# A change to a kernel

A Trainium2 kernel in raw Bass. Each change is traced through the code before it is run; then its result is given, and at the end why.

## The inputs

From the reference program:

~~~python
D_MODEL = 1024
BATCH = 1
SEQ = 256
DEPTH = 2
GRID_W = 64
CTX_LEN = 256
N_EVEN = (DEPTH + 1) // 2
N_ODD = DEPTH // 2
D_FF = 4 * D_MODEL
NORM_EPS = 1e-6
NEG_INF = -1e30
FNET_GROUPS = 8
FNET_GROUP_W = 64
FNET_W = FNET_GROUPS * FNET_GROUP_W
SSD_HEAD_DIM = 64
SSD_HEADS = 24
SSD_GROUPS = 4
SSD_HPG = SSD_HEADS // SSD_GROUPS
SSD_STATE = 128
SSD_INNER = SSD_HEADS * SSD_HEAD_DIM
SSD_CONV_DIM = SSD_INNER + 2 * SSD_GROUPS * SSD_STATE
SSD_CONV_W = 5
SSD_CHUNK = 128
EVEN_IN = FNET_W + SSD_INNER + SSD_CONV_DIM + 2 * SSD_HEADS
EVEN_MIX = FNET_W + SSD_INNER
HEAD_DIM = 64
WIN_Q_HEADS = 8
WIN_KV_HEADS = 2
WIN_GQA = WIN_Q_HEADS // WIN_KV_HEADS
WIN_RADIUS = 128
WIN_BLOCK = 128
NA_HEADS = 8
NA_ROWS = 8
NA_COLS = 16
ODD_IN = (WIN_Q_HEADS + 2 * WIN_KV_HEADS) * HEAD_DIM + 3 * NA_HEADS * HEAD_DIM
ODD_MIX = (WIN_Q_HEADS + NA_HEADS) * HEAD_DIM
ROPE_THETA = 10000.0
kernel_name = "hybrid_fourier_ssd_window_na_prefix_trunk"
~~~

The reference program's inputs, by name, type and shape:

~~~text
x: float32 [1, 256, 1024]
c: float32 [1, 1024]
ctx: float32 [1, 256, 1024]
c_ctx: float32 [1024]
w_mod: float32 [2, 1024, 6144]
b_mod: float32 [2, 6144]
norm_mix_g: float32 [2, 1024]
norm_ff_g: float32 [2, 1024]
w_ff1: float32 [2, 1024, 4096]
w_ff2: float32 [2, 4096, 1024]
w_in_even: float32 [1, 1024, 4656]
conv_w: float32 [1, 5, 2560]
conv_b: float32 [1, 2560]
dt_bias: float32 [1, 2, 24]
a_log: float32 [1, 2, 24]
d_skip: float32 [1, 24]
ssd_norm_g: float32 [1, 1536]
w_out_even: float32 [1, 2048, 1024]
w_in_odd: float32 [1, 1024, 2304]
q_norm_win: float32 [1, 64]
k_norm_win: float32 [1, 64]
sink_win: float32 [1, 8]
q_norm_na: float32 [1, 64]
k_norm_na: float32 [1, 64]
rpb_na: float32 [1, 8, 15, 31]
w_out_odd: float32 [1, 1024, 1024]
~~~

## The kernel

This version passes the check below. Parts that the changes do not touch are left out, as marked.

~~~python
import math
from contextlib import ExitStack
import concourse.bass as bass
from concourse import mybir
import numpy as np
ALU = mybir.AluOpType
ACT = mybir.ActivationFunctionType
AX = mybir.AxisListType.X
F32 = mybir.dt.float32
F32R = mybir.dt.float32r
P = 128
D = 1024
SEQ = 256
CTX = 256
T = SEQ + CTX
NCH = T // P
KT = D // P
NMOD = 6 * KT
D_FF = 4 * D
EPS = 1e-6
NEG = -1e30
GRID_W = 64
FN_W = 512
FN_T = FN_W // P
G = 4
R = 6
HD = 64
GX = R * HD
XT = GX // P
NS = 128
NH = G * R
INNER = NH * HD
COL_Z = FN_W
COL_X = COL_Z + INNER
COL_B = COL_X + INNER
COL_C = COL_B + G * NS
COL_DT = COL_C + G * NS
CONV_T = (INNER + 2 * G * NS) // P
CONV_W = 5
PADW = SEQ + CONV_W - 1
RING = 4
BASE = 16512
AHEAD = 2
LEAD = 3
FF_CHUNKS = D_FF // D
QUADS = 4
MG0 = 3
MI0 = NMOD // (MG0 * QUADS)
NR0 = MG0 + 1
MU0 = NR0 * KT
MR0 = 3
MRH = 2 * MR0
HT = KT // 2
MG1 = FF_CHUNKS
MI1 = NMOD // (MG1 * QUADS)
MR1 = 4
MOD_WITH = (0, 1, 2, 4, 5, 7, 9, 11, 13, 14)
MOD_AFTER = (0, 2, 4, 5, 7, 8, 10, 11)
MOD_ROW, MOD_COL, MOD_ADD = 14, 15, 15
B_GEMM = (0, 1)
B_TR = 2
B_AUX = (3, 7)
B_SEG = 4
B_Y = 6
B_TOK = (4, 5, 6, 7)
X_BANKS = (3, 5, 6, 0, 1)
SCAN_F = (2, 3, 0, 1)
SCAN_B = (3, 2, 1, 0)
STATES = [("f", 2), ("b", 3), ("f", 3), ("b", 2), ("f", 0), ("b", 1)]
NQ = 16
NKH = 10
ODD_AT = {"qn": (768, SEQ), "kn": (1280, T), "qw": (0, SEQ), "kw": (512, T)}
ODD = [(kind, int(i), ODD_AT[kind][0] + P * int(i), ODD_AT[kind][1]) if kind != "v" else ("v", int(i), 640 if i == "0" else 1664 + P * int(i), T)
       for kind, i in (q.split(".") for q in ("v.0 kw.0 kn.0 kn.1 v.1 qw.0 qw.1 v.2 qw.2 qw.3 kn.2 qn.0 qn.1 kn.3 qn.2 qn.3 v.3 v.4").split())]
NORM_FF0, NORM_MIX1, NORM_FF1 = ("norm", 0, "ff"), ("norm", 1, "mix"), ("norm", 1, "ff")
LEADS = [NORM_FF0, NORM_MIX1, NORM_FF1]
LEAD_BANKS = (4, 5)
HOISTED = 3
HI_ON_ACT = (0, 1, 2, 4, 6)
MOD_AFTER_LEAD = (3, 4, 6, 7, 8, 9, 10, 11)
# ... lines 81 to 89 left out
    dftw = np.zeros((P, 2 * P))
# ... lines 91 to 95 left out
    dfts = np.zeros((P, 2, SEQ))
# ... lines 97 to 126 left out
ATTN = [(t, qt) for t in range(8) for qt in range(2)]
NORM0 = ("norm", 0, "mix")
PICK_W = 64
C0_A = 4 * P + PICK_W
C0_W = 6 * P + 2 * P + 2 * SEQ + PICK_W
EVEN_W = SEQ // 2 + 1
C1_W = 2 * SEQ + 4 * P + 2 * P
def script():
    s = [("vecs",)]
    pending, due = [], []
    def unit_done():
        for d in due:
            d[0] -= 1
        while due and due[0][0] <= 0:
            s.append(due.pop(0)[1])
    def mods(g, k):
        s.append(("mu", g, k))
        unit_done()
        if k == KT - 1:
            due.extend([[1, ("mrow", g)], [2, ("mcol", g)]])
    s.append(("xsq",))
    s += [("xin", f) for f in range(HT)]
    s += [("mu", 0, k) for k in (0, 1)] + [("xnt", f) for f in (0, 1)]
    s += [("mu", 0, k) for k in (2, 3, 4)] + [("xnt", f) for f in (2, 3)]
    s += [("mu", 0, k) for k in (5, 6, 7)] + [("wload", u) for u in range(2)]
    s += [("mrow", 0), ("xnt", 4), ("xnt", 5), ("mcol", 0), ("wsplit", 0), NORM0, ("xnt", 6), ("xnt", 7), ("xin", HT)]
    s += [("mu", 1, 0), ("mu", 1, 1), ("early", 0), ("mu", 1, 2), ("mu", 1, 3), ("early", 1), ("mu", 1, 4), ("mu", 1, 5),
          ("mu", 1, 6), ("mu", 1, 7), ("wload", 2), ("prime",), ("mrow", 1), ("early", 2), ("mcol", 1), ("early", 3), ("half",)]
    s += [("xin", f) for f in range(HT + 1, KT)]
    def gemm(kind, i):
        for t in pending:
            s.append(("silu" if ("taps", t) in s else "taps", t))
        s.append(("gemm", kind, i))
        pending[:] = [t for t in pending if ("silu", t) not in s]
        unit_done()
        if kind == "conv":
            pending.append(i)
    rest = [(j, k) for j in range(2, NR0) for k in range(KT)]
    dft = {2: [("dtraw",)], 3: [("dtcol",)], 4: [("dtcum",)], 5: [("arow",)], 6: [("dftw", 0)], 7: [("dfts", 0), ("dftw", 1)], 8: [("dfts", 1), ("dftw", 2)]}
    for n, (kind, t) in enumerate([("conv", t) for t in conv_tiles(0)] + [("fn", t) for t in range(FN_T)]):
        gemm(kind, t)
        for g, k in rest[MOD_WITH[n]:MOD_WITH[n + 1]]:
            mods(g, k)
        s.extend(dft.get(n, []))
    for g, k in rest[MOD_WITH[9]:]:
        mods(g, k)
    s += [("silu", t) for t in pending if ("taps", t) in s]
    pending[:] = [t for t in pending if ("silu", t) not in s]
    s += [("dfts", 2), ("dftw", 3), ("dfts", 3)]
    for g in range(G):
        zs = [("z", XT * g + i) for i in range(XT)]
        if g < G - 1:
            convs = [("conv", t) for t in conv_tiles(g + 1)]
            slots = convs + [None] * (5 - len(convs)) + zs
        else:
            slots = zs + [None] + [("outA", m) for m in range(4)]
        def slot(n):
            if slots[n]:
                gemm(*slots[n])
        def states(i, n):
            for d, ch in STATES[i:i + n]:
                s.append(("state", g, d, ch))
        def mixsplits(half, *tiles):
            if g == G - 1:
                s.extend(("mixsplit", half, f) for f in tiles)
        ch = SCAN_F
        if g == 0:
            s += [("toks", g, c_) for c_ in ch]
            s.append(("cb", g))
            s.append(("seg", g, "f", ch[0]))
        slot(0)
        states(0, 3)
        if g:
            s.append(("ysum", g - 1))
        states(3, 3)
        s.append(("seg", g, "b", ch[0]))
        mixsplits(0, 0)
        last = g == G - 1
        if last:
            s.extend(("xskip", g, i) for i in range(XT))
            s.append(("seg", g, "f", ch[1]))
        slot(1)
        if not last:
            s.extend(("xskip", g, i) for i in range(XT))
        if g:
            s.append(("ynorm", g - 1))
# ... lines 213 to 285 left out
def mlp_plan(layer, after=MOD_AFTER):
    g = [("ff1", m) for m in range(KT)] + [("ff2", m) for m in range(KT)]
    plan = []
    for n, q in enumerate(g):
        plan.append(q)
        if layer == 0 and n in after:
            plan.append(("mod", after.index(n)))
    return plan
def conv_tiles(g):
    return [12 + g, 16 + g] + [XT * g + i for i in range(XT)]
def trunk(nc, x, ctx, w_mod, vectors, w_ff1, w_ff2, w_in_even, w_dt, w_out_even, w_in_odd, rpb_na, w_out_odd,
          consts0, consts1, out):
    steps = script()
    def tile_of(w, t):
        return w[bass.ds(t, 1)].rearrange("t p k n -> (t p) k n")
    def mod_rows(layer, k, col, width):
        return w_mod[layer][P * k:P * k + P, bass.ds(col, width)]
    def source(kind, i):
        if kind == "fn":
            return tile_of(w_in_even, i)
        if kind == "z":
            return tile_of(w_in_even, COL_Z // P + i)
        if kind == "conv":
            return tile_of(w_in_even, COL_X // P + i)
        if kind in ("outA", "outB"):
            return tile_of(w_out_even, KT * (kind == "outB") + i)
        if kind == "outO":
            return tile_of(w_out_odd, i)
        return tile_of(w_in_odd, {o[:2]: o[2] for o in ODD}[(kind, i)] // P)
# ... lines 315 to 321 left out
    def job(key, bank, freed=None, filled=None, n=1):
        if not filled:
            in_full[bank] += n
        if not freed:
            in_free[bank] += n
        jobs[key] = (bank, in_full[bank] - n + 1)
        filled_by[key] = filled or (f"full{bank}", jobs[key][1])
        freed_by[key] = freed or (f"free{bank}", in_free[bank])
        free_before[key] = last.get(bank)
        last[bank] = freed_by[key]
    for st in steps:
# ... lines 333 to 370 left out
        elif k == "mlp":
# ... lines 372 to 376 left out
            if st[1] == 0:
                job(st + ("mrow",), B_AUX[1], filled=("mfull_done", MG1), freed=("row_done", NR0 + MG1))
                job(st + ("mcol",), B_TR, filled=("mcol_done", NR0 + MG1), freed=("modc_done", NR0 + MG1))
            consumed += [None] * (FF_CHUNKS * 2 * KT - 4) + [(f"full{b}", in_full[b] - i) for i in (1, 0) for b in B_GEMM]
# ... lines 381 to 389 left out
        elif k == "lead":
            j = LEADS.index(st[1])
            job(st, B_Y, filled=("shift_done", j + 1), freed=("cvec_done", j + 1))
            if st[1] != NORM_MIX1:
                for i, b in enumerate(B_GEMM):
                    job(st + (i,), LEAD_BANKS[i], filled=(f"full{b}", in_full[b] + 1), freed=("zr_done", 2 * j + i + 1))
        elif k == "norm":
            n_sq += 1
            n_var += 1
            job(st, B_AUX[0], freed=("var_done", n_var))
        elif k == "dtraw":
            job(st, B_AUX[0], freed=("dtrow_done", 1))
        elif k == "dtcol":
            job(st, B_AUX[0], freed=("dtv_done", 1))
        elif k == "arow":
            job(st, B_AUX[0], freed=("arow_done", 1))
        elif k == "dtcum":
            job(st, B_AUX[0], freed=("dtx_done", 2))
            job(st + ("tot",), B_AUX[0], freed=("dtx_done", 3))
        elif k == "dftw":
            for q in range(2):
                job(st + (q,), (B_AUX[0], B_Y)[q], freed=("vf_done", 2 * st[1] + q + 1))
        elif k == "dfts":
            n_mix += 1
            job(st, B_TR, freed=("mix_done", n_mix))
        elif k == "toks":
            job(st, (B_TR, B_Y)[nk % 2], freed=("xdt_done", nk))
        elif k == "ynorm":
            n_mix += XT
        elif k == "vtok":
            job(st, B_TR, freed=("vtok_done", nk))
        elif k == "ysum":
            n_var += 1
            job(st, B_TR, freed=("var_done", n_var))
        elif k == "state":
            job(st, (B_AUX + (B_Y,))[(nk - 1) % 3], freed=("ent_done", nk))
        elif k == "cb":
            job(st, B_AUX[0])
        elif k == "hstat":
            job(st, B_AUX[n_aux % 2], freed=("hv_done", nk))
            n_aux += 1
        elif k == "yoff":
            for i, (q, none) in enumerate((("f", SCAN_F[0]), ("b", SCAN_B[0]))):
                if st[2] != none:
                    job(st + (q,), B_SEG + i)
        elif k == "y":
            job(st, (B_Y, B_TR)[(nk - 1) % 2])
        elif k == "rot":
            job(st, B_Y)
        elif k == "dup":
            job(st, B_TR, freed=("kd_done", st[1] + 1))
# ... lines 441 to 457 left out
    with ExitStack() as stack:
        at = [BASE]
        assert BASE % 256 == 128
        def place(name, shape, dt=F32, offset=None):
            size = 4 * int(np.prod(shape[1:]))
            if offset is None:
                grain = 256 if size >= 1024 else 64
                at[0] += (at[0] % 64 and 64 - at[0] % 64) + (grain == 256) * ((BASE - at[0]) % 256 // 64 * 64)
                offset = at[0]
                at[0] += size
            assert offset + size <= 229344, (name, offset, size)
            return nc.alloc_sbuf_tensor_at(name, shape, dt, offset=offset)
# ... lines 470 to 536 left out
        wdt = place("wdt", [P, KT, 2 * NH], offset=o)
# ... lines 538 to 540 left out
        arow = place("arow", [2 * NH, T], offset=o + 6912)
# ... lines 542 to 569 left out
        dftw = c0[:, C0_A + 2 * P:C0_A + 4 * P]
        dfts = c0[:, C0_A + 4 * P:C0_W].rearrange("p (k l) -> p k l", k=2)
# ... lines 572 to 589 left out
        rows = nc.dram_tensor("acum_rows", (2 * G, NCH, R, P), F32, kind="Internal").ap()
        ps = stack.enter_context(nc.psum_tensor("ps", [P, 8, 512], F32))
        sem = lambda n: stack.enter_context(nc.semaphore(n))
# ... lines 593 to 606 left out
        S = {n: sem(n) for n in names}
# ... lines 608 to 615 left out
        def signalled(what):
            return S[what] if what in S else (bank_full if what[:4] == "full" else bank_free)[int(what[-1])]
        def filled(key):
            what, n = filled_by[key]
            return signalled(what), n
        def emptied(key):
            what, n = free_before[key]
            return signalled(what), n
        def filling(key):
            return bank_full[jobs[key][0]]
        def ledger():
            counts, last_result = {}, []
            def signal(s_):
                counts[s_] = counts.get(s_, 0) + 1
                last_result[:] = [s_, counts[s_]]
                return s_
            def freeing(key):
                what, n = freed_by[key]
                last_result[:] = [signalled(what), n]
                return signalled(what)
            def latest():
                return tuple(last_result)
            return signal, freeing, latest, counts
        def operands(st):
            if st[1] in ("outA", "outB"):
                half = int(st[1] == "outB")
                return mix_hi[half], mix_lo[half]
            return a_hi, a_lo
        odd_tokens = {o[:2]: o[3] for o in ODD}
        def tokens(st):
            return odd_tokens.get(st[1:], SEQ if st[1] == "outO" else T)
# ... lines 647 to 678 left out
        def step_used(st, f):
            if f < KT - 1:
                return pair_used, (KT - 1) * LEADS.index(st) + f + 1
            return lead_full[st][1]
        reader = {("norm", 0, "ff"): ("gemm", "outA", KT - 1),
                  ("norm", 1, "mix"): ("mlp", 0), "attn": ("gemm", "v", 4), ("norm", 1, "ff"): ("gemm", "outO", KT - 1)}
        def readers(st):
            r = reader.get(st)
            if r and r[0] == "mlp":
                return [(bank_full[b], jobs[r + (b,)][1] - 1 + FF_CHUNKS * KT) for b in B_GEMM]
            return [filled(r)] if r else []
        def entering(d, ch):
            i = scans[d].index(ch) - 1
            return None if i < 0 else i
        def y_jobs(g, ch):
            return [q for q in [("y", g, ch), ("yoff", g, ch, "f"), ("yoff", g, ch, "b")] if q in jobs]
        def st_S(i, par):
            return ("S", i, par)
        def exponential_done(i, par):
            if ATTN[i][0] < 4:
                return exp_done, i + 1
            what, n = freed_by[st_S(i, par)]
            return signalled(what), n
        def decay_tile(c):
            return eys[3] if c == 14 else eys[c % 3]
        def head_col(st):
            return NH * dirs[st[2]] + R * st[1]
        def rms_of(st):
            if st[0] == "norm":
                return None
            return nt[:, qk_n[st[1:]] % 2, 0:odd_tokens[st[1:]]]
        def ktile(kind, i):
            if kind[0] == "q":
                return qT[:, i + 4 * (kind == "qn"), :]
            return kT[:, i + (kind == "kn"), :]
        def slot_free(u):
            what, n = consumed[u - RING]
            return signalled(what), n
        def loop_slot_free(st, n):
            k, back = (n - RING, 0) if n >= RING else (n - RING + 2 * KT, 1)
            b, first = jobs[st + (B_GEMM[k % 2],)]
            return bank_full[b], first + k // 2 - back * KT, KT
        def moving_rows(w_, u, half):
            return w_[:, u % RING, 4 * half:4 * half + 4, :].rearrange("p k n -> p (k n)")
# ... lines 723 to 725 left out
        def _(sp):
            def load(u, src):
                if u >= RING:
                    sp.wait_ge(*slot_free(u))
                sp.dma_start(raw[:, u % RING, :, :], src).then_inc(raw_in[u % RING], 16)
            def fetch(n):
                j, kk = n // KT, n % KT
                if j < 2:
                    if n >= MRH:
                        sp.wait_ge(mu_used, n - MRH + 1)
                    src = mod_rows(0, kk, 0, 2 * D).rearrange("p (a c) -> p a c", a=2)[:, :, 4 * P * j:4 * P * j + 4 * P]
                    sp.dma_start(mhalf[:, n % MRH, :, :], src).then_inc(modh_in[n % MRH], 16)
                    return
                m = n - 2 * KT
                sp.wait_ge(mu_used, n - MR0 + 1 if m >= MR0 else 2 * KT)
                sp.dma_start(mring[:, m % MR0, :], mod_rows(0, kk, QUADS * MI0 * P * (j - 1), QUADS * MI0 * P)).then_inc(mod_in[m % MR0], 16)
            def fetch_rows(c):
                g, ch = seg_l[2 * c][1], seg_l[2 * c][3]
                for di in range(2):
                    sp.dma_start(decay_tile(c)[:, di, :, :], rows[G * di + g, ch:ch + 1, :, :].broadcast_to([P, R, P])).then_inc(rows_in[c % 3][di], 16)
            for st in steps:
                if st == ("arow",):
                    sp.wait_ge(arow_done, 1)
                    for dg in range(2 * G):
                        sp.dma_start(rows[dg].rearrange("c r l -> r c l"), arow[R * dg:R * dg + R, :].rearrange("r (c l) -> r c l", c=NCH)).then_inc(rows_out, 16)
                elif st == ("dftw", 0):
                    sp.wait_ge(rows_out, 16 * 2 * G)
                    fetch_rows(0)
                elif st == ("dfts", FN_T - 1):
                    sp.wait_ge(*filled(st))
                    fetch_rows(1)
                    sp.wait_ge(mu_used, MU0)
                    fetch_rows(2)
                elif st[0] == "y" and y_n[st] + 3 < NCH * G and y_n[st] + 3 != 14:
                    sp.wait_ge(*filled(st))
                    fetch_rows(y_n[st] + 3)
                elif st == ("ygate", G - 2):
                    sp.wait_ge(*filled(("y", G - 2, SCAN_F[-1])))
                    sp.wait_ge(gated, G - 1)
                    fetch_rows(14)
                if st[0] == "mu":
                    _, j, kk = st
                    n = KT * j + kk
                    if j < 2:
                        fetch(n)
                    elif n + MR0 < MU0:
                        fetch(n + MR0)
                elif st == ("xsq",):
                    for t in range(NCH):
                        src = (x, ctx)[t // 2][0, P * (t % 2):P * (t % 2) + P, :]
                        sp.dma_start(xload[:, t, :], src).then_inc(x_in[t], 16)
                elif st == ("prime",):
                    sp.dma_start(wdt[:, :, :], w_dt).then_inc(wdt_in, 16)
                    sp.dma_start(c0[:, C0_A:C0_W], consts0[:, C0_A:C0_W]).then_inc(dft_in, 16)
                elif st[0] in ("wload", "gemm"):
# ... lines 781 to 793 left out
                elif st == ("mlp", 1):
                    u0 = unit[st]
                    j0 = [jobs[st + (b,)][1] for b in B_GEMM]
                    def fetch(cc, n, first):
                        k, back = (n - RING) % (2 * KT), int(n < RING)
                        if first and back:
                            sp.wait_ge(*slot_free(u0 + n))
                        elif k < KT:
                            sp.wait_ge(bank_full[B_GEMM[k % 2]], j0[k % 2] + k // 2 - back * (KT // 2) + cc * (KT // 2))
                        else:
                            sp.wait_ge(unit_done, k - KT + 1 - back * KT + cc * KT)
                        src = tile_of((w_ff1, w_ff2)[n >= KT], cc * KT + (FF_CHUNKS * KT + n % KT))
                        sp.dma_start(raw[:, (u0 + n) % RING, :, :], src).then_inc(raw_in[(u0 + n) % RING], 16)
# ... lines 807 to 811 left out
                elif st[0] == "mlp":
                    L = st[1]
# ... lines 814 to 833 left out
            for q in range(4):
                t, c_ = q // 2, 512 * (q % 2)
                sp.wait_ge(fin_done, q + 1)
                sp.dma_start(out[0, P * t:P * t + P, c_:c_ + 512], fin[:, t, c_:c_ + 512]).then_inc(out_in, 16)
            sp.wait_ge(out_in, 64)
        @block.gpsimd
        def _(pool):
# ... lines 841 to 848 left out
            for st in steps:
# ... lines 850 to 864 left out
                elif st[0] == "state":
                    _, g, d, ch = st
                    n, di = st_n[st], dirs[d]
                    pool.wait_ge(xdt_done, tok_n[("toks", g, ch)] + 1)
                    pool.wait_ge(dtx_done, 3)
                    if n >= 4:
                        pool.wait_ge(*filled(st_l[n - 4]))
                    if n % 4 >= 2 and g:
                        pool.wait_ge(*filled(("y", g - 1, SCAN_F[-1])))
                    pool.tensor_tensor(heads(xws[n % 4]), heads(xdt[:, di, ch, :]),
                                       dts["dte"][:, ch, NH * di + R * g:NH * di + R * g + R].unsqueeze(2).broadcast_to([P, R, HD]),
                                       ALU.mult).then_inc(xw_done, 1)
        @block.scalar
        def _(act):
            signal, freeing, latest, counts = ledger()
            def high(u, passes=0):
                act.wait_ge(raw_in[u % RING], 16 * (u // RING + 1) + passes)
                nc.scalar.activation(w_hi[:, u % RING, :, :], raw[:, u % RING, :, :], ACT.Copy).then_inc(hi_done, 1)
            def shift_high(st):
                L, sh = st[1], shift_of[st]
                act.wait_ge(modc_done, mods_ready[st])
                nc.scalar.activation(shp[:, :, 0:2], mod[:, L, sh:sh + KT, :], ACT.Copy).then_inc(signal(shh_done), 1)
            def plain_high(st, f):
# ... lines 888 to 906 left out
                act.wait_ge(*latest())
                nc.scalar.activation(a_hi[:, f, c_:c_ + ntok], u32[:, f % 2, 0:ntok], ACT.Copy).then_inc(signal(vhi_done), 1)
            act.dma_start(vec[:, :, :], vectors).then_inc(vec_in, 16)
            act.dma_start(c0[:, 0:C0_A], consts0[:, 0:C0_A]).then_inc(c0_in, 16)
            for st in steps:
# ... lines 912 to 960 left out
                        if f >= 2:
                            act.wait_ge(split_done, split_at[st] + f - 1)
                        else:
                            act.wait_ge(vsplit_done, KT * j + KT - 1 + f)
                        for i in range(ntok // SEQ):
                            last_half = i == ntok // SEQ - 1
                            nc.scalar.activation(u32[:, f % 2, SEQ * i:SEQ * i + SEQ], nt[:, f % 2, SEQ * i:SEQ * i + SEQ], ACT.Identity,
                                                 bias=mod[:, st[1], shift_of[st] + f, i:i + 1], scale=coefA[:, f, i:i + 1]).then_inc(signal(uo_done if last_half else act_seq), 1)
                        if f in HI_ON_ACT:
                            act.wait_ge(*latest())
                            if st != NORM_FF1:
                                act.wait_ge(*step_used(st, f))
                            nc.scalar.activation(a_hi[:, f, 0:ntok], u32[:, f % 2, 0:ntok], ACT.Copy).then_inc(signal(ahi_done), 1)
                        if f == 1 and st != NORM_FF1:
                            act.wait_ge(*filled(("lead", st)))
                            nc.scalar.activation(crow[0:4, :], ps[0:4, jobs[("lead", st)][0], 0:2 * P], ACT.Copy).then_inc(signal(crow_done), 1)
                        if f == (KT - 1 if st == NORM_FF1 else 4):
                            high(u0 + 4)
                elif k == "dtraw":
                    act.wait_ge(wdt_in, 16)
                    nc.scalar.activation(wdt_hi[:, :, :], wdt[:, :, :], ACT.Copy).then_inc(signal(wdthi_done), 1)
                elif k == "dtcol":
                    act.wait_ge(dtv_done, 1)
                    nc.scalar.activation(dts["t2"][:, :, :], dts["tmp"][:, :, :], ACT.Abs).then_inc(signal(act_seq), 1)
                    act.wait_ge(*latest())
                    nc.scalar.activation(dts["t3"][:, :, :], dts["t2"][:, :, :], ACT.Exp, scale=-1.0).then_inc(signal(dte_done), 1)
                    act.wait_ge(*latest())
                    nc.scalar.activation(dts["ea"][:, :, :], dts["t3"][:, :, :], ACT.Ln, bias=1.0).then_inc(signal(dtln_done), 1)
                elif k == "dfts":
                    b = jobs[st][0]
                    act.wait_ge(*filled(st))
                    if st[1]:
                        act.wait_ge(mix_done, st[1])
                    nc.scalar.activation(sines, ps[:, b, :].rearrange("p (s t) -> p s t", s=2)[:, :, EVEN_W:SEQ], ACT.Copy).then_inc(signal(sines_done), 1)
                elif k == "arow":
                    b = jobs[st][0]
                    act.wait_ge(*filled(st))
                    nc.scalar.activation(arow[:, :], ps[0:2 * NH, b, :], ACT.Copy).then_inc(signal(arow_done), 1)
                elif k == "dtcum":
                    b = jobs[st][0]
                    act.wait_ge(*filled(st))
                    nc.scalar.activation(acum[:, :, :], ps[:, b, 0:192].rearrange("p (c h) -> p c h", c=NCH), ACT.Copy).then_inc(signal(act_seq), 1)
                    nc.scalar.activation(dts["ea"][:, :, :], ps[:, b, 0:192].rearrange("p (c h) -> p c h", c=NCH), ACT.Exp).then_inc(signal(dtx_done), 1)
                    nc.scalar.activation(dts["dte"][:, :, :], ps[:, b, 192:384].rearrange("p (c h) -> p c h", c=NCH), ACT.Exp).then_inc(signal(dtx_done), 1)
                    b = jobs[st + ("tot",)][0]
                    act.wait_ge(*filled(st + ("tot",)))
                    nc.scalar.activation(dts["tot"][:, :, :], ps[:, b, 0:192].rearrange("p (c h) -> p c h", c=NCH), ACT.Exp).then_inc(signal(dtx_done), 1)
                elif k == "xin":
                    b = jobs[st][0]
# ... lines 1010 to 1081 left out
                elif k == "xskip":
                    _, g, i = st
                    act.wait_ge(xbc_done, 5 * g + 3 + i)
                    if g == G - 1:
                        act.wait_ge(*filled(("y", g - 1, SCAN_F[-1])))
                    nc.scalar.activation(mixF[:, FN_T + XT * g + i, :], xbc[:, g % 2, 2 + i, :], ACT.Copy,
                                         scale=dsk[:, XT * g + i:XT * g + i + 1]).then_inc(signal(xskip_done), 1)
# ... lines 1089 to 1092 left out
                elif k == "seg":
                    n, di = seg_n[st], dirs[st[2]]
                    ey = decay_tile(n // 2)
                    if n == 0:
                        act.wait_ge(dtx_done, 3)
                    act.wait_ge(rows_in[n // 2 % 3][di], 16 * (n // 6 + 1))
                    for r in range(R):
# ... lines 1100 to 1103 left out
                elif k == "ygate":
                    g = st[1]
                    act.wait_ge(gated, g + 1)
                    nc.scalar.activation(gate[:, :, :], mixF[:, FN_T + XT * g:FN_T + XT * g + XT, :], ACT.Square).then_inc(signal(ysq_done), 1)
                elif k == "ysum":
                    b = jobs[st][0]
# ... lines 1110 to 1166 left out
                elif k == "mlp":
                    L = st[1]
# ... lines 1169 to 1171 left out
                    def one_pass(cc, first, last):
                        n = 0
                        for kind, m in plan:
# ... lines 1175 to 1194 left out
                            if n == MOD_ROW:
                                act.wait_ge(mcol_done, NR0 + cc)
                                act.wait_ge(mfull_done, 1 + cc)
                                nc.scalar.activation(mrow[:, 0:MI1 * P], ps[:, B_AUX[1], 0:MI1 * P], ACT.Copy).then_inc(row_done, 1)
                            n += 1
                    one_pass(0, True, False)
# ... lines 1201 to 1229 left out
        def _(dve):
            v = nc.vector
            signal, freeing, latest, counts = ledger()
            def low(u, passes=0):
                dve.wait_ge(hi_done, u + 1 + passes)
                v.tensor_tensor(w_lo[:, u % RING, :, :], raw[:, u % RING, :, :], w_hi[:, u % RING, :, :].bitcast(F32),
                                ALU.subtract).then_inc(lo_done, 1)
            def gating(st):
                n, i, b = z_n[st], st[2] % XT, jobs[st][0]
                dve.wait_ge(zt_done, n + 1)
                if i == 0 and n:
                    dve.wait_ge(*filled(("ysum", st[2] // XT - 1)))
                v.scalar_tensor_tensor(out=gate[:, i, :], in0=zt[:, :], scalar=1.0, in1=ps[:, b, :],
                                           op0=ALU.add, op1=ALU.mult).then_inc(signal(gate_done), 1)
            def residual(st, key, m, L, gate_tile):
                b = jobs[key][0]
                dve.wait_ge(*filled(key))
                halves = tokens(st) // SEQ
                for i in range(halves):
                    hs = hT[:, m, SEQ * i:SEQ * i + SEQ]
                    v.scalar_tensor_tensor(out=hs, in0=ps[:, b, SEQ * i:SEQ * i + SEQ],
                                               scalar=mod[:, L, gate_tile, i:i + 1], in1=hs, op0=ALU.mult, op1=ALU.add).then_inc(signal(h_done if i == halves - 1 else dve_seq), 1)
# ... lines 1252 to 1264 left out
            def plain_low(st, f):
                j, ntok, c_ = LEADS.index(st), width_of[st], first_col[st]
                dve.wait_ge(vhi_done, KT * j + f + 1)
                v.tensor_tensor(a_lo[:, f, c_:c_ + ntok], u32[:, f % 2, 0:ntok], a_hi[:, f, c_:c_ + ntok].bitcast(F32), ALU.subtract).then_inc(vsplit_done, 1)
            v.memset(coefA[:, 0, 0:1], 0.0).then_inc(signal(hid_done), 1)
            v.memset(coefA[:, 0, 1:2], 0.0).then_inc(signal(hid_done), 1)
            for st in steps:
# ... lines 1272 to 1346 left out
                    def scaled(f):
                        if KT * j + f >= 2:
                            dve.wait_ge(uo_done, KT * j + f - 1)
                        v.tensor_tensor(nt[:, f % 2, 0:ntok], hT[:, f, 0:ntok], rms, ALU.mult).then_inc(signal(nt_done), 1)
# ... lines 1351 to 1363 left out
                            dve.wait_ge(*latest())
                        v.tensor_tensor(a_lo[:, f, 0:ntok], u32[:, f % 2, 0:ntok], a_hi[:, f, 0:ntok].bitcast(F32), ALU.subtract).then_inc(signal(split_done), 1)
                        if f + 2 < KT:
                            scaled(f + 2)
                        if f == (KT - 1 if st == NORM_FF1 else 4):
                            dve.wait_ge(ccol_done, j + 1)
                            v.tensor_copy(cvec[:, :, :], ps[:, jobs[("lead", st)][0], 2 * P:2 * P + 4].rearrange("p (t s) -> p t s", t=2)).then_inc(cvec_done, 1)
                            for i in range(2):
                                dve.wait_ge(*lead_full[st][i])
                                if st == NORM_MIX1:
                                    to = vT[:, :] if ODD[i][0] == "v" else ktile(*ODD[i][:2])
                                else:
                                    to = hr[:, i, 0:ntok]
                                    if st == NORM_FF1:
                                        dve.wait_ge(hq_done, FF_CHUNKS * KT)
                                v.tensor_tensor(to, ps[:, LEAD_BANKS[i], 0:ntok], rms, ALU.mult).then_inc(zr_done, 1)
                        if f == (KT - 1 if st == NORM_FF1 else 5):
                            low(u0 + 4)
                elif k == "dtraw":
                    dve.wait_ge(wdthi_done, 1)
                    v.tensor_tensor(wdt_lo[:, :, :], wdt[:, :, :], wdt_hi[:, :, :].bitcast(F32), ALU.subtract).then_inc(signal(wdtlo_done), 1)
                    b = jobs[st][0]
                    dve.wait_ge(*filled(st))
                    v.tensor_copy(dtrow[:, :], ps[0:2 * NH, b, :]).then_inc(signal(dtrow_done), 1)
                elif k == "dtcol":
                    b = jobs[st][0]
                    dve.wait_ge(*filled(st))
                    v.tensor_tensor(dts["tmp"][:, :, :], ps[:, b, 0:192].rearrange("p (c h) -> p c h", c=NCH),
                                             bc[:, None, 48:96].broadcast_to([P, NCH, 48]), ALU.add).then_inc(signal(dtv_done), 1)
                    dve.wait_ge(dte_done, 1)
                    v.tensor_scalar(dts["dt"][:, :, :], dts["t3"][:, :, :], 1.0, None, ALU.add).then_inc(signal(dve_seq), 1)
                    dve.wait_ge(*latest())
                    v.tensor_scalar(dts["dt"][:, :, :], dts["dt"][:, :, :], -1.0, None, ALU.add).then_inc(signal(dve_seq), 1)
                    dve.wait_ge(*latest())
                    v.tensor_tensor(dts["dt"][:, :, :], dts["t3"][:, :, :], dts["dt"][:, :, :], ALU.subtract).then_inc(signal(dve_seq), 1)
                    dve.wait_ge(dtln_done, 1)
                    dve.wait_ge(*latest())
                    v.tensor_tensor(dts["dt"][:, :, :], dts["dt"][:, :, :], dts["ea"][:, :, :], ALU.add).then_inc(signal(dve_seq), 1)
                    dve.wait_ge(*latest())
                    v.scalar_tensor_tensor(out=dts["dt"][:, :, :], in0=dts["tmp"][:, :, :], scalar=0.0, in1=dts["dt"][:, :, :],
# ... lines 1404 to 1406 left out
                elif k == "gemm":
# ... lines 1408 to 1410 left out
                    if st[1] == "fn":
                        dve.wait_ge(*filled(st))
                        if st[2] >= 2:
                            dve.wait_ge(*filled(("dftw", st[2] - 2, 1)))
                        v.tensor_copy(uf[:, st[2] % 2, :], ps[:, b, :]).then_inc(signal(uf_done), 1)
                    elif st[1] == "z":
# ... lines 1417 to 1445 left out
                elif k == "dftw":
                    if st[1]:
                        dve.wait_ge(*filled(("dfts", st[1] - 1)))
                    for q in range(2):
                        b = jobs[st + (q,)][0]
# ... lines 1451 to 1462 left out
                elif k == "toks":
                    _, g, ch = st
                    if ch == SCAN_F[0]:
                        if g == 0:
                            dve.wait_ge(*filled(("dfts", FN_T - 1)))
                        else:
                            for q in y_jobs(g - 1, SCAN_F[-1]):
# ... lines 1470 to 1476 left out
                elif k == "state":
# ... lines 1478 to 1485 left out
                    if st_n[st] % len(STATES) == 0:
                        dve.wait_ge(dtx_done, 3)
                    if old is None:
                        v.tensor_copy(hent[:, di, new, :], ps[:, b, 0:GX]).then_inc(signal(ent_done), 1)
                    else:
                        v.tensor_tensor(heads(hent[:, di, new, :]), heads(hent[:, di, old, :]),
                                            dts["tot"][:, ch, NH * di + R * g:NH * di + R * g + R].unsqueeze(2).broadcast_to([P, R, HD]), ALU.mult).then_inc(signal(dve_seq), 1)
                        dve.wait_ge(*latest())
                        v.tensor_tensor(hent[:, di, new, :], hent[:, di, new, :], ps[:, b, 0:GX], ALU.add).then_inc(signal(ent_done), 1)
# ... lines 1495 to 1559 left out
                    def one_pass(cc, first, last):
                        for n in range(2 * KT):
                            if not (last and n >= 2 * KT - AHEAD) and not (first and n < HOISTED):
                                low(u0 + n + AHEAD, cc * (2 * KT))
                            if n < KT:
                                dve.wait_ge(hq_done, h0 + n + 1 + cc * KT)
                                v.tensor_copy(b_hi[:, n, 0:SEQ], hq[:, n % 2, 0:SEQ]).then_inc(hidhi_done, 1)
                                dve.wait_ge(hidhi_done, h0 + n + 1 + cc * KT)
                                v.tensor_tensor(b_lo[:, n, 0:SEQ], hq[:, n % 2, 0:SEQ], b_hi[:, n, 0:SEQ].bitcast(F32),
                                                ALU.subtract).then_inc(hid_done, 1)
# ... lines 1570 to 1573 left out
                elif k == "mlp":
                    L = st[1]
# ... lines 1576 to 1630 left out
                elif k == "hnorm":
# ... lines 1632 to 1637 left out
                    if qk_n[st[1:]]:
                        dve.wait_ge(qn_done, qk_n[st[1:]])
                    v.tensor_tensor(c_, r_, r_, ALU.mult).then_inc(signal(dve_seq), 1)
                    dve.wait_ge(*latest())
                    v.scalar_tensor_tensor(out=c_, in0=ps[:, b, 0:odd_tokens[st[1:]]], scalar=HD * EPS, in1=c_, op0=ALU.add, op1=ALU.mult).then_inc(signal(hv_done), 1)
                    v.scalar_tensor_tensor(out=x_, in0=x_, scalar=vt[:, 2, g_q[st[1]]:g_q[st[1]] + 1],
                                           in1=r_, op0=ALU.mult, op1=ALU.mult).then_inc(signal(dve_seq), 1)
                    dve.wait_ge(hv_done, qk_n[st[1:]] + 1)
                    v.tensor_scalar(c_, c_, -0.5 / HD, 1.5, ALU.mult, ALU.add).then_inc(signal(dve_seq), 1)
                    dve.wait_ge(*latest())
                    v.tensor_tensor(x_, x_, c_, ALU.mult).then_inc(signal(qn_done), 1)
                elif k == "rot":
                    x_ = ktile(*st[1:])[:, 0:SEQ]
# ... lines 1651 to 1709 left out
                elif k == "out":
                    dve.wait_ge(grow_done, 2)
                    dve.wait_ge(htok_done, 4)
                    for q in range(4):
                        t, c_ = q // 2, 512 * (q % 2)
                        dve.wait_ge(*filled(("acc", q)))
                        v.tensor_tensor(nt[:, q % 2, :], ps[:, B_TOK[q], :], grow[:, c_:c_ + 512], ALU.mult).then_inc(signal(dve_seq), 1)
                        dve.wait_ge(*latest())
                        v.tensor_tensor(fin[:, t, c_:c_ + 512], nt[:, q % 2, :], fin[:, t, c_:c_ + 512], ALU.add).then_inc(signal(fin_done), 1)
        @block.tensor
        def _(pe):
            mm = nc.tensor.matmul
            def product(out_ap, n, hi, lo, ntok, ready=None):
                for k in range(KT):
                    if ready:
                        pe.wait_ge(ready[0], ready[1] + k)
                    for j, (w_, x_) in enumerate(((w_hi, hi), (w_hi, lo), (w_lo, hi))):
                        ins = mm(out_ap, w_[:, n % RING, k, :], (x_[k][:, 0:ntok] if type(x_) is list else x_[:, k, 0:ntok]), start=(k == 0 and j == 0), stop=(k == KT - 1 and j == 2))
                return ins
            def pair_product(outs, tiles_, hi, lo, ntok, ready, second_waits, ks=range(KT)):
                def part(i, k):
                    for j, (w_, x_) in enumerate(((w_hi, hi), (w_hi, lo), (w_lo, hi))):
                        ins = mm(outs[i], w_[:, tiles_[i] % RING, k, :], (x_[k][:, 0:ntok] if type(x_) is list else x_[:, k, 0:ntok]), start=(k == 0 and j == 0), stop=(k == KT - 1 and j == 2))
                    return ins
# ... lines 1734 to 1742 left out
            def row_product(b, unit_, kk, width):
                for q in range(QUADS):
                    ins = mm(ps[32 * q:32 * q + 32, b, 0:width], sil32[:, kk, :], unit_[:, width * q:width * q + width],
                             start=(kk == 0), stop=(kk == KT - 1), skip_group_check=True)
                return ins
            def columns(b, n):
                for i in range(n):
                    ins = mm(ps[:, b, 2 * QUADS * i:2 * QUADS * i + 2 * QUADS], mrow[:, P * i:P * i + P], pick, start=True, stop=True)
                return ins
            n_sq = 0
            for st in steps:
# ... lines 1754 to 1807 left out
                    def part(i, kk):
                        for q, (w_, x_) in enumerate(((w_hi, a_hi), (w_hi, a_lo), (w_lo, a_hi))):
                            ins = mm(ps[:, LEAD_BANKS[i], 0:ntok], w_[:, slot + i, kk, :], x_[:, kk, c_:c_ + ntok], start=(kk == 0 and q == 0), stop=(kk == KT - 1 and q == 2))
                        return ins
# ... lines 1812 to 1860 left out
                elif k == "dtcum":
# ... lines 1862 to 1872 left out
                    if free_before[st + ("tot",)]:
                        pe.wait_ge(*emptied(st + ("tot",)))
                    mm(ps[:, b, 0:192], ones, dts["dta"][:, :, :].rearrange("p c h -> p (c h)"), start=True, stop=True).then_inc(filling(st + ("tot",)), 1)
                elif k == "early" or (k == "gemm" and st in starts):
                    ks = range(KT)
# ... lines 1878 to 1950 left out
                elif k == "arow":
                    pe.wait_ge(dtx_done, 3)
                    b = jobs[st][0]
                    if free_before[st]:
# ... lines 1955 to 2004 left out
                elif st == ("mlp", 1):
                    u0, h0 = unit[st], FF_CHUNKS * KT
                    def quarter(q, u, m, begin, end):
                        t, half = q // 2, q % 2
                        for j, (x_, w_) in enumerate(((b_hi, w_hi), (b_hi, w_lo), (b_lo, w_hi))):
                            ins = mm(ps[:, B_TOK[q], :], x_[:, m, P * t:P * t + P], moving_rows(w_, u, half), start=(begin and j == 0), stop=(end and j == 2))
                        return ins
                    def rows_of_h():
                        pe.wait_ge(h_done, mlp_h[1])
                        for q in range(4):
                            t, half = q // 2, q % 2
                            key = ("htok", q)
                            b = jobs[key][0]
                            if free_before[key]:
                                pe.wait_ge(*emptied(key))
                            for i in range(4):
                                ins = nc.tensor.transpose(ps[:, b, P * i:P * i + P], hT[:, 4 * half + i, P * t:P * t + P], ident)
                            ins.then_inc(filling(key), 1)
                    def one_pass(cc, first, last):
# ... lines 2024 to 2038 left out
                        for m in range(KT - 2 if last else KT):
# ... lines 2040 to 2044 left out
                            for q in range(4):
                                ins = quarter(q, u, m, first and m == 0, False)
                            ins.then_inc(unit_done, 1)
                        if last:
                            for q in range(4):
# ... lines 2050 to 2059 left out
                elif k == "mlp":
                    L = st[1]
# ... lines 2062 to 2186 left out
_INS = ["x", "ctx", "w_mod", "vectors", "w_ff1", "w_ff2", "w_in_even", "w_dt", "w_out_even", "w_in_odd", "rpb_na", "w_out_odd"]
def vectors(inputs):
    get = lambda name: np.asarray(inputs[name])
    out = np.zeros((P, 4, P), np.float32)
    cols = [get("b_mod").reshape(-1, P), get("norm_mix_g").reshape(-1, P), get("norm_ff_g").reshape(-1, P)]
    out[:, 0, :] = np.concatenate(cols).T
    out[:, 1, 0:120] = np.concatenate([get("conv_w")[0].reshape(-1, P), get("conv_b")[0].reshape(-1, P)]).T
    cols = [get("ssd_norm_g")[0].reshape(-1, P), get("c").reshape(-1, P), get("c_ctx").reshape(-1, P)]
    cols += [np.tile(get(name), (1, 2)) for name in ("q_norm_win", "k_norm_win", "q_norm_na", "k_norm_na")]
    out[:, 2, 0:32] = np.concatenate(cols).T
    out[:, 3, :] = np.concatenate([get(name).reshape(-1) for name in ("a_log", "dt_bias", "d_skip", "sink_win")])
    return out
def tiled(w):
    a = np.asarray(w)
    a = a.reshape(-1, a.shape[-2] // D, KT, P, a.shape[-1] // P, P)
    return a.transpose(0, 1, 4, 3, 2, 5).reshape(-1, P, KT, P)
def neighbour_bias(rpb):
    rows = np.arange(SEQ) // GRID_W
    cols = np.arange(SEQ) % GRID_W
    r = rows[None, :] - rows[:, None] + 7
    c = np.clip(cols[None, :] - cols[:, None] + 15, 0, 30)
    first = np.clip(cols - 8, 0, GRID_W - 16)[:, None]
    inside = (cols[None, :] >= first) & (cols[None, :] < first + 16)
    a = np.where(inside, np.asarray(rpb)[0][:, r, c], np.float32(NEG))
    return a.reshape(8, 2, P, SEQ).transpose(2, 1, 0, 3)
def laid_out(inputs):
    arrays = {name: np.asarray(inputs[name]) for name in _INS if name not in ("w_dt", "vectors")}
    arrays["vectors"] = vectors(inputs)
    w_in = arrays["w_in_even"][0]
    arrays["w_dt"] = w_in[:, COL_DT:].reshape(KT, P, 2 * NH).transpose(1, 0, 2)
    arrays["w_in_even"] = tiled(w_in[:, :COL_DT])
    for name in ("w_ff1", "w_ff2", "w_out_even", "w_in_odd", "w_out_odd"):
        arrays[name] = tiled(arrays[name])
    rows = np.asarray(inputs["w_ff2"])[1].reshape(-1, P, KT, P)
    arrays["w_ff2"] = np.concatenate([arrays["w_ff2"][:FF_CHUNKS * KT], rows])
    arrays["rpb_na"] = neighbour_bias(arrays["rpb_na"])
    return {name: np.ascontiguousarray(arrays[name]) for name in _INS}
def kernel(**inputs):
# ... lines 2225 to 2232 left out
    for name, a in arrays.items():
        maps[f"in_{name}"] = a
        args.append(nc.dram_tensor(f"in_{name}", a.shape, _mybir.dt.from_np(a.dtype), kind="ExternalInput").ap())
    args.append(nc.dram_tensor("out_0", (1, SEQ, D), _mybir.dt.float32, kind="ExternalOutput").ap())
# ... lines 2237 to 2240 left out
~~~

## The check

Each version is built for the chip and then run in the instruction-level simulator with its race detector on. The run must end, and the outputs must be finite and agree with the reference within bounds. A version can fail by a data race, a semaphore race, a deadlock, NaN or inf, wrong values, a read of memory that it has not written, or a refusal by the build. The simulator fills memory that was never written with NaN and refuses most reads of bytes that still belong to an earlier tile.

## Change 1, to the kernel above

~~~diff
--- before.py
+++ after.py
@@ -54,7 +54,7 @@
 MG1 = FF_CHUNKS
 MI1 = NMOD // (MG1 * QUADS)
 MR1 = 4
-MOD_WITH = (0, 1, 2, 4, 5, 7, 9, 11, 13, 14)
+MOD_WITH = (0, 1, 2, 3, 4, 5, 6, 7, 8, 9)
 MOD_AFTER = (0, 2, 4, 5, 7, 8, 10, 11)
 MOD_ROW, MOD_COL, MOD_ADD = 14, 15, 15
 B_GEMM = (0, 1)
@@ -162,17 +162,24 @@
         if kind == "conv":
             pending.append(i)
     rest = [(j, k) for j in range(2, NR0) for k in range(KT)]
-    dft = {2: [("dtraw",)], 3: [("dtcol",)], 4: [("dtcum",)], 5: [("arow",)], 6: [("dftw", 0)], 7: [("dfts", 0), ("dftw", 1)], 8: [("dfts", 1), ("dftw", 2)]}
+    dft = {1: [("wdt",)], 2: [("dtraw",)], 3: [("dtcol",)], 4: [("dtcum",)], 5: [("arow",)], 6: [("dftw", 0)], 7: [("dfts", 0), ("dftw", 1)], 8: [("dfts", 1), ("dftw", 2)]}
     for n, (kind, t) in enumerate([("conv", t) for t in conv_tiles(0)] + [("fn", t) for t in range(FN_T)]):
         gemm(kind, t)
         for g, k in rest[MOD_WITH[n]:MOD_WITH[n + 1]]:
             mods(g, k)
         s.extend(dft.get(n, []))
-    for g, k in rest[MOD_WITH[9]:]:
-        mods(g, k)
+    late = rest[MOD_WITH[9]:]
+    def fill(n):
+        for q in late[:n]:
+            mods(*q)
+        del late[:n]
+    fill(2)
     s += [("silu", t) for t in pending if ("taps", t) in s]
     pending[:] = [t for t in pending if ("silu", t) not in s]
-    s += [("dfts", 2), ("dftw", 3), ("dfts", 3)]
+    s += [("dfts", 2), ("dftw", 3)]
+    fill(1)
+    s.append(("dfts", 3))
+    fill(1)
     for g in range(G):
         zs = [("z", XT * g + i) for i in range(XT)]
         if g < G - 1:
@@ -191,7 +198,10 @@
                 s.extend(("mixsplit", half, f) for f in tiles)
         ch = SCAN_F
         if g == 0:
-            s += [("toks", g, c_) for c_ in ch]
+            for c_ in ch:
+                s.append(("toks", g, c_))
+                fill(1)
+            unit_done()
             s.append(("cb", g))
             s.append(("seg", g, "f", ch[0]))
         slot(0)
@@ -405,7 +415,7 @@
             job(st, B_AUX[0], freed=("arow_done", 1))
         elif k == "dtcum":
             job(st, B_AUX[0], freed=("dtx_done", 2))
-            job(st + ("tot",), B_AUX[0], freed=("dtx_done", 3))
+            job(st + ("tot",), B_Y, freed=("dtx_done", 3))
         elif k == "dftw":
             for q in range(2):
                 job(st + (q,), (B_AUX[0], B_Y)[q], freed=("vf_done", 2 * st[1] + q + 1))
@@ -751,9 +761,10 @@
                 elif st == ("dftw", 0):
                     sp.wait_ge(rows_out, 16 * 2 * G)
                     fetch_rows(0)
-                elif st == ("dfts", FN_T - 1):
-                    sp.wait_ge(*filled(st))
+                elif st == ("toks", 0, SCAN_F[1]):
+                    sp.wait_ge(*filled(("dfts", FN_T - 1)))
                     fetch_rows(1)
+                elif st == ("cb", 0):
                     sp.wait_ge(mu_used, MU0)
                     fetch_rows(2)
                 elif st[0] == "y" and y_n[st] + 3 < NCH * G and y_n[st] + 3 != 14:
@@ -976,7 +987,7 @@
                             nc.scalar.activation(crow[0:4, :], ps[0:4, jobs[("lead", st)][0], 0:2 * P], ACT.Copy).then_inc(signal(crow_done), 1)
                         if f == (KT - 1 if st == NORM_FF1 else 4):
                             high(u0 + 4)
-                elif k == "dtraw":
+                elif k == "wdt":
                     act.wait_ge(wdt_in, 16)
                     nc.scalar.activation(wdt_hi[:, :, :], wdt[:, :, :], ACT.Copy).then_inc(signal(wdthi_done), 1)
                 elif k == "dtcol":
@@ -1379,9 +1390,10 @@
                                 v.tensor_tensor(to, ps[:, LEAD_BANKS[i], 0:ntok], rms, ALU.mult).then_inc(zr_done, 1)
                         if f == (KT - 1 if st == NORM_FF1 else 5):
                             low(u0 + 4)
-                elif k == "dtraw":
+                elif k == "wdt":
                     dve.wait_ge(wdthi_done, 1)
                     v.tensor_tensor(wdt_lo[:, :, :], wdt[:, :, :], wdt_hi[:, :, :].bitcast(F32), ALU.subtract).then_inc(signal(wdtlo_done), 1)
+                elif k == "dtraw":
                     b = jobs[st][0]
                     dve.wait_ge(*filled(st))
                     v.tensor_copy(dtrow[:, :], ps[0:2 * NH, b, :]).then_inc(signal(dtrow_done), 1)
~~~

### Trace

1. Hunks in order.
 - `MOD_WITH` changes, so layer-0 row products of groups 2 and 3 spread differently over the nine first gemms.
 - `dft` gains `("wdt",)` at n=1. The products left over are issued by `fill` around `dfts`.
 - `fill(1)` follows each `toks` of g=0, then an extra `unit_done()` comes before `cb`.
 - The `tot` job moves from `B_AUX[0]` (bank 3) to `B_Y` (bank 6).
 - SP: `fetch_rows(1)` moves to the second `toks`, and `fetch_rows(2)` to `cb`.
 - ACT and DVE: the `wdt_hi` and `wdt_lo` splits move from `dtraw` to `wdt`.

2. Script arithmetic. `rest` has 2*8 = 16 entries.
 - The new table gives one entry per gemm, `rest[0]` to `rest[8]`, which is (2,0)..(2,7) and (3,0). `late` holds the 7 entries (3,1)..(3,7).
 - `fill(2)` emits (3,1),(3,2). `fill(1)` after `dftw 3` emits (3,3), and `fill(1)` after `dfts 3` emits (3,4).
 - The four `toks` trips emit (3,5),(3,6),(3,7) and nothing. Every product is issued once, in order.

3. Are the row and column steps still issued?
 - (2,7) comes at n=7. `due` then holds counts 1 and 2. The gemm of n=8 emits `mrow 2`, and `mods(3,0)` emits `mcol 2`.
 - (3,7) comes after the third `toks`. The fourth fill is empty, so it calls no `unit_done`. The explicit call emits `mrow 3`, and the gemm of `slot(0)` emits `mcol 3`.
 - Both come before the first `state` of g=0. Nothing is stranded.

4. Is group 3's accumulation disturbed while it is open?
 - `row_product` starts at kk=0 and ends at kk=7. Its job line is left out, but the row copy of the printed mlp code reads `B_AUX[1]`, bank 7.
 - The steps now interleaved use `dftw` banks 3 and 6, `dfts` bank 2, `toks` banks 2 and 6, and the `fn` gemm in `B_GEMM`, banks 0 and 1. None is bank 7.
 - By the Trainium skill (PSUM), a `first_mm` clears bits over its own 2 KiB bank and quadrants only. Matmuls in the other banks leave the partial sum alone.
 - `state` takes `(B_AUX + (B_Y,))[(nk - 1) % 3]`. Its second job takes bank 7, after `mrow 3` in job order, so `free_before` names that row copy.

5. The bank 2 chain: `dfts 3`, the alternating `toks`, then `mcol 3` after `slot(0)`. Each job's predecessor comes from `last.get(bank)` in step order, so the moved `mcol` inherits the last bank-2 `toks` release, an `xdt_done` count. The counts are derived from the new script rather than written as constants.

6. The `tot` move. Its job has `freed=("dtx_done", 3)` and fills `full6`.
 - ACT rereads `b = jobs[st + ("tot",)][0]`, waits on its fill, then increments `dtx_done` for the third time.
 - The next bank-6 job is `dftw 0`, q=1. Its predecessor is now `dtx_done` 3, so the write waits for ACT's read.
 - On bank 3 the next job is `arow`, whose predecessor becomes `dtx_done` 2, after the `ea` and `dte` reads. PE's `arow` waits for 3 anyway.
 - Does PE write bank 6? It prints the wait on `emptied(st + ("tot",))` and `ps[:, b, 0:192]`. The assignment of `b` lies in lines left out. A stale `b` would be wrong, but no printed line shows one.

7. The `wdt` split.
 - ACT waits `wdt_in` 16. SP issues that load at `prime`, before the first conv gemm, so the bytes have a writer. DVE waits `wdthi_done` 1 before subtracting.
 - `dtraw` on DVE keeps its fill wait and copy. The ACT branch for `dtraw` held only the split.
 - `wdt` needs no bank and calls no `job`. It precedes PE's `dtraw` product on both producing queues.
 - Could the earlier write hit live bytes? It follows ACT's own `mrow 1` work and all `xin` steps in program order. The placement of `wdt_hi` is left out.
 - Each `latest()` printed in these branches follows its own branch's signal, so the extra signals do not redirect it.

8. SP fetches of the last products.
 - Step n fetches n+3 while below 32. (3,4) is n=28 and fetches 31, waiting for `mu_used` 29. PE supplies that after `mu(3,4)`, with no need for later SP work.
 - SP reaches `("toks", 0, SCAN_F[1])` next and waits for `dfts 3`, already earlier on PE. At `cb` it waits for `MU0` = 32.
 - PE's `mu(3,7)` stands after the third `toks`. That needs bank 2 released by DVE's first `toks`, and DVE waits for `dfts 3`. Slabs 29 to 31 are already requested. No cycle appears.

9. Lifetimes are the real change. `mring` was last read before `dfts 2` on PE, so the fill of `dfts 3` also implied that all products had finished. Now (3,4)..(3,7) follow `dfts 3`.
 - `fetch_rows(2)` still waits for `mu_used` 32 before writing `eys[2]`.
 - `fetch_rows(1)` waits only for `dfts 3`. Does `eys[1]` overlap `mring`? The old code put the `mu_used` wait after `fetch_rows(1)` and before `fetch_rows(2)`. That fits only tile 2 sharing product storage, but the placement is left out.
 - `eys[0]` was already fetched while products ran.

10. The same question applies to `xdt`, `xws` and any `toks` output.
 - DVE's first `toks` waits for `dfts 3`, which points to a reuse of Fourier storage. That fill no longer proves that `mring` or `sil32` is dead.
 - Pool's first state can write `xws[0]` once `xdt_done` is 1, possibly while (3,7) still reads a slab.
 - No printed address joins these buffers to `mring` or `sil32`, so this stays a risk and not a finding.

11. SP's row tiles against their users. `seg` waits for `rows_in[n // 2 % 3][di]` with its own count. Tiles 0, 1 and 2 are still fetched in order and before the first `y` refill, which targets tile 3. The move changes no count, and the increments of 16 remain.

12. Weighing. Script order, bank releases, semaphore counts and the split's writers all close. The riskiest new access is `mring` being read after `dfts 3`. For the explicitly fetched third decay tile, `sp.wait_ge(mu_used, MU0)` closes it. Hidden overlaps with `eys[1]`, `xdt` or `xws`, and the hidden `b` of `tot`, leave some doubt. The forecast is a pass, with a data race as the main alternative.

Verdict before the run: it passes the check (chance of passing: 72 in 100).

### Result

The version passed the check. It also gave the right result on a Trainium2 chip.

## Why change 1 passed

A near version deadlocked:

~~~text
DeadlockException: Deadlock detected!
simulate(): machine quiescent with 25 timeline(s) still parked — deadlock:
  Core 0: PE waits for SP, SP waits for PE.
  The program has branches, so an instruction said to be still to come may never run.
  Core 0: PE is stuck at I-6303 (Matmult, kernel.py:1756): mod_in0 (Sem126) is 80 and must be >= 96. SP I-238 (DMACopy, kernel.py:751) would add 16, but comes 2 instructions after I-235, where SP is stuck.
  Core 0: SP is stuck at I-235 (DMACopy, kernel.py:755): mu_used (Sem151) is 31 and must be >= 32. PE I-6306 (Matmult, kernel.py:1
~~~

From that version to this one:

~~~diff
--- before.py
+++ after.py
@@ -762,7 +762,8 @@
                     sp.wait_ge(rows_out, 16 * 2 * G)
                     fetch_rows(0)
-                elif st == ("dfts", FN_T - 1):
-                    sp.wait_ge(*filled(st))
+                elif st == ("toks", 0, SCAN_F[1]):
+                    sp.wait_ge(*filled(("dfts", FN_T - 1)))
                     fetch_rows(1)
+                elif st == ("cb", 0):
                     sp.wait_ge(mu_used, MU0)
                     fetch_rows(2)
~~~

The new script puts `("mu", 3, 4)` to `("mu", 3, 7)` after `("dfts", 3)`. SP walks the same steps. Slab 31, the last, is fetched at `("mu", 3, 4)`, where n is 28, through `fetch(n + MR0)`.

In the near version SP still stops at `("dfts", FN_T - 1)` with `sp.wait_ge(mu_used, MU0)`, which asks for 32. Only PE's product 31 can bring the count from 31 to 32, and that product needs the slab SP has not yet requested.

The message fits this. `mu_used` is 31 and must be 32. Slab 31 is m = 15, ring slot 0, the sixth load there, so PE needs `mod_in0` at 96 and has 80. The DMA that would add 16 stands behind SP's wait.

This version puts that wait under `elif st == ("cb", 0):`, after `("mu", 3, 4)`. Fetching slab 31 needs only `mu_used` 29, which PE reaches after product 28. The wait for 32 then has all its slabs requested. The `dfts` wait with `fetch_rows(1)` moves to the second `toks`, also after that request.

The rule comes from the code and the message: SP issues in program order, so a wait must not stand before the load that its own increment depends on.

The trace in hindsight. The forecast was right. Step 8 decided it: slab 31 is requested before SP waits for 32.

Step 8 is false in one detail: the third `toks` "needs bank 2 released by DVE's first `toks`". `(B_TR, B_Y)[nk % 2]`, with nk counted from 1 as `("xdt_done", nk)` implies, gives the first and third `toks` bank 6. The absence of a cycle stands.

Step 4 is false in listing the `fn` gemm among the steps interleaved with group 3: the last of the nine gemms comes before `("mu", 3, 0)`, and the next gemm, in `slot(0)`, comes after `mrow 3`. It also leaves out `mcol 2`, which follows `("mu", 3, 0)`.

Step 11 is false in saying the first `y` refill "targets tile 3": it is `fetch_rows(3)`, and `decay_tile(3)` is `eys[0]`.

Step 12 credits the `mu_used` wait with protecting storage, while its position avoids the deadlock.

Steps 4, 6, 7, 9 and 10 rest partly on left-out lines. The clean run settles the doubts about `tot`'s `b` and the overlaps with `eys[1]`, `xdt` and `xws` in the simulator; the chip result was right too.

To carry over. When work is moved later in a step script that several in-order queues follow, check each wait for a total count: the queue must already have issued every load that the counted work needs.
